# A change to a kernel

A Trainium2 kernel in Tile. Each change is traced through the code before it is run; then its result is given, and at the end why.

## The inputs

From the reference program:

~~~python
D_MODEL = 1024
BATCH = 1
SEQ = 256
DEPTH = 2
CHUNK = 64
SB_BLOCK = 128
EPS = 1e-6
GLA_HEADS = 4
GLA_HEAD_K = 64
GLA_HEAD_V = 128
GLA_DK = GLA_HEADS * GLA_HEAD_K
GLA_DV = GLA_HEADS * GLA_HEAD_V
GLA_GATE_RANK = 16
GLA_GATE_NORMALIZER = 16.0
SB_HEADS = 8
SB_HEAD_DIM = 64
SB_D = SB_HEADS * SB_HEAD_DIM
MIX_WIDTH = GLA_DV + SB_D
IN_WIDTH = 2 * GLA_DK + 2 * GLA_DV + GLA_GATE_RANK + 3 * SB_D
CONV_WIDTH = 31
D_FF = -(-8 * D_MODEL // (3 * 256)) * 256
N_EVEN = (DEPTH + 1) // 2
N_ODD = DEPTH // 2
DEPTH_2 = 1
RET_HEADS = 4
RET_QK_DIM = 256
RET_V_DIM = 256
RET_QK = RET_HEADS * RET_QK_DIM
RET_V = RET_HEADS * RET_V_DIM
POOL_WINDOWS = (2, 4, 8, 16)
POOL_GROUPS = 4
POOL_GROUP_DIM = 256
POOL_WIDTH = POOL_GROUPS * POOL_GROUP_DIM
N_BRANCH = 2
IN_WIDTH_2 = 2 * RET_QK + 2 * RET_V + POOL_WIDTH + N_BRANCH * D_MODEL
D_FF_2 = 2816
ROPE_BASE = 10000.0
NORM_EPS = 1e-6
FFN_RES_WEIGHT = 0.5
_drawn_inputs = setup_inputs
def setup_inputs(seed=0):
    out = dict(first_inputs(seed))
    for name, value in second_inputs(seed + 1).items():
        if name != "x":
            out[name + "_2"] = value
    return out
def setup_inputs(seed=0):
    import zlib
    import numpy as np
    out = dict(_drawn_inputs(seed))
    spreads = {}
    factors = {'hy_sb_q_norm': 4.607,
     'hy_sb_k_norm': 5.044,
     'cv_b_pw1': 5.343,
     'cv_ln_b': 5.667,
     'cv_b_pw2': 3.514,
     'norm_ffn1_2': 8.0,
     'norm_mix_2': 5.706,
     'gate_bias_2': 8.0,
     'pool_scale_2': 25.351,
     'norm_ffn2_2': 29.088,
     'norm_final_2': 8.269}
    for name, (base, spread) in spreads.items():
        noise = np.random.default_rng([zlib.crc32(name.encode()), seed]).standard_normal(out[name].shape)
        drawn = base * np.exp(spread * noise) if base else spread * noise
        out[name] = __import__('jax').numpy.asarray(drawn.astype(out[name].dtype))
    for name, factor in factors.items():
        out[name] = (out[name] * factor).astype(out[name].dtype)
    return out
~~~

## The kernel

This version passes the check below. Parts that the changes do not touch are left out, as marked.

~~~python
from contextlib import ExitStack
import numpy as np
import concourse.bass as bass
import concourse.tile as tile
from concourse import mybir
from concourse._compat import with_exitstack
F32 = mybir.dt.float32
F32R = mybir.dt.float32r
I32 = mybir.dt.int32
AF = mybir.ActivationFunctionType
ALU = mybir.AluOpType
PSUM = bass.MemoryType.PSUM
P = 128
T = 256
D = 1024
KT = D // P
DFF = 2816
NF = DFF // P
CW = 31
PAD = CW - 1
EPS = 1e-6
CH = 2048
POOL_WINDOWS = (2, 4, 8, 16)
NK = 272
KG_AT = 4
NRAW = 3
NPART = 14
PW = 512
VEC = {}
# ... lines 30 to 38 left out
NV = _at
CST = {}
# ... lines 41 to 44 left out
NCST = _at
# ... lines 46 to 55 left out
    def put(name, v):
        a, n = CST[name]
        c[:, a:a + n] = v
    put("ident", np.eye(P))
    put("ntri", -(i[:, None] > i[None, :]).astype(f))
    same = (i[:, None] // 64) == (i[None, :] // 64)
# ... lines 62 to 64 left out
    def put2(name, v):
        a, n = CST2[name]
        c2[:, a:a + n] = np.asarray(v).reshape(P, n)
    half = 128
# ... lines 69 to 75 left out
    same = (s_ // 64) == (t_ // 64)
# ... lines 77 to 93 left out
def two_blocks(ctx: ExitStack, tc, xT, wall, wkg, vec, cst, cst2, gate2, out):
    nc = tc.nc
    const = ctx.enter_context(tc.tile_pool(name="const", bufs=1))
    wraw = ctx.enter_context(tc.tile_pool(name="wraw", bufs=NRAW))
    whl = ctx.enter_context(tc.tile_pool(name="whl", bufs=NPART))
    big = ctx.enter_context(tc.tile_pool(name="big", bufs=20))
    tmp = ctx.enter_context(tc.tile_pool(name="tmp", bufs=2))
    hid = ctx.enter_context(tc.tile_pool(name="hid", bufs=4))
    pacc = ctx.enter_context(tc.tile_pool(name="pacc", bufs=1, space=PSUM))
    pwk = ctx.enter_context(tc.tile_pool(name="pwk", bufs=4, space=PSUM))
    ctx.enter_context(tc.manual_schedule())
    uid = [0]
    def nm(s):
        uid[0] += 1
        return f"{s}_{uid[0]}"
    BUFS = {"h": 5, "xs": 8, "keep": 4, "c2": 4, "big": 20}
    def b512(s, dt=F32, tag="big"):
        return big.tile([P, 512], dt, tag=tag, name=nm(s), bufs=BUFS[tag])
    def t512(s, dt=F32):
        return tmp.tile([P, 512], dt, tag="t512", name=nm(s), bufs=6)
    def t384(s, n=384):
        return tmp.tile([P, 384], F32, tag="t384", name=nm(s), bufs=6)[:, :n]
    def small(s, n, dt=F32):
        return tmp.tile([P, n], dt, tag=f"sm_{s}{n}", name=nm(s))
    def ps512(s):
        return pwk.tile([P, 512], F32, tag="wk", name=nm(s))
    def acc512(i):
        return pacc.tile([P, 512], F32, tag=f"acc{i}", name=nm(f"acc{i}"))
    def v3(ap, a):
        return ap.rearrange("p (a t) -> p a t", a=a)
    def half(i):
        return slice(i * T, i * T + T)
    def mm(o, a, b, start, stop, skip=False):
        nc.tensor.matmul(o, a, b, start=start, stop=stop, skip_group_check=skip)
    def lowpart(lo, x, hi):
        nc.vector.tensor_tensor(lo, x, hi.bitcast(F32), ALU.subtract)
    sides = []
    def side(g):
        sides.append(g)
    def tick(feed=None):
        for g in list(sides):
            if next(g, sides) is sides:
                sides.remove(g)
        if feed is None:
            feed = 4 if len(ws.out) - ws.taken < 6 else 3 if ws.extra else 2
        ws.feed(feed)
    class Weights:
        def __init__(self):
            self.chunks = []
            n = 0
            for i in range(wall.shape[0]):
                if i == KG_AT:
                    for j in range(2):
                        self.chunks.append((wkg[:, j * 4 * NK:(j + 1) * 4 * NK], NK))
                self.chunks.append((wall[i], PW))
            self.parts = [(c, j) for c in range(len(self.chunks)) for j in range(4)]
            self.raw, self.out, self.freed, self.taken = [], [], set(), 0
            self.ring, self.more, self.extra, self.cap, self.apart = [], [], 0, None, ()
            self.low = nc.vector
        def dma(self):
            src, w = self.chunks[len(self.raw)]
            raw = wraw.tile([P, CH], F32, tag="raw", name=nm("raw"))
            nc.sync.dma_start(raw[:, :4 * w], src)
            self.raw.append(raw)
        def room(self):
            n = len(self.out)
            return n < len(self.parts) and (n in self.apart or self.own() or self.lent())
        def own(self):
            return len(self.ring) < NPART or self.ring[-NPART] in self.freed
        def lent(self):
            return sum(i not in self.freed for i in self.more[-self.extra:]) < self.extra if self.extra else False
        def make(self):
            assert self.room(), len(self.out)
# ... lines 167 to 169 left out
            if len(self.out) not in self.apart and self.own():
                self.ring.append(len(self.out))
                hi, lo = (whl.tile([P, PW], F32R, tag=t, name=nm(t))[:, :w] for t in ("hi", "lo"))
            else:
                if len(self.out) not in self.apart:
                    self.more.append(len(self.out))
                hi, lo = (b512(t, F32R)[:, :w] for t in ("hi", "lo"))
            nc.scalar.activation(hi, raw, AF.Copy)
            self.low.tensor_tensor(lo, raw, hi.bitcast(F32), ALU.subtract)
            self.out.append((hi, lo))
            if j == 3 and len(self.raw) < len(self.chunks):
                self.dma()
        def feed(self, n):
            while n > 0 and self.room() and not (self.cap and len(self.out) >= self.cap):
                self.make()
                n -= 1
        def take(self, n=1):
            ids = list(range(self.taken, self.taken + n))
            self.taken += n
            while len(self.out) < self.taken:
                self.make()
            return ids
        def free(self, ids):
            self.freed.update(ids)
    ws = Weights()
    class Cols:
        def __init__(self, width=256, n=4):
            self.ids, self.w, self.n = [], width, n
        def at(self, k, c, n):
            per = KT // self.n
            while len(self.ids) <= k // per:
                self.ids += ws.take()
            hi, lo = ws.out[self.ids[k // per]]
            o = (k % per) * self.w + c
            return hi[:, o:o + n], lo[:, o:o + n]
        def free(self):
            ws.free(self.ids)
    xh = [None] * KT
    xl = [None] * KT
    def fm(o, ch, c, ks=range(KT), skip=False, first=True):
        for k in ks:
            wh, wl = ch.at(k, c, P)
            mm(o, wh, xh[k], first and k == 0, False, skip)
            mm(o, wh, xl[k], False, False, skip)
            mm(o, wl, xh[k], False, k == KT - 1, skip)
    def tm(o, ch, tt, n, ks=range(KT), skip=False, first=True):
        ts = slice(tt * P, tt * P + P)
        for k in ks:
            wh, wl = ch.at(k, 0, n)
            mm(o, xh[k][:, ts], wh, first and k == 0, False, skip)
            mm(o, xl[k][:, ts], wh, False, False, skip)
            mm(o, xh[k][:, ts], wl, False, k == KT - 1, skip)
    class KGemm:
        def __init__(self, order, rhs, done, tail=4, halves=None):
            self.acc, self.halves = None, halves
            self.order, self.rhs, self.done, self.tail = order, rhs, done, tail
            self.ids = {}
        def take(self, i):
            if i not in self.ids:
                self.ids[i] = ws.take(2)
        def one(self, i, d):
            if self.acc is None:
                self.acc = [acc512(b) for b in range(4)]
            self.take(i)
            wh, wl = ws.out[self.ids[i][d // 4]]
            h, l = self.rhs(self.order[i])
            o = self.acc[d // 2][:, half(d % 2)]
            cs = slice((d % 4) * P, (d % 4) * P + P)
            last = i == len(self.order) - 1
            mm(o, wh[:, cs], h, i == 0 and d % 2 == 0, False, True)
            mm(o, wh[:, cs], l, False, False, True)
            mm(o, wl[:, cs], h, False, last, True)
        def step(self, i):
            if i < len(self.order) - self.tail:
                for d in range(8):
                    self.one(i, d)
                ws.free(self.ids[i])
                tick()
        def finish(self):
            n = len(self.order)
            a = n - self.tail
            for b in range(2):
                for i in range(a, n - 1):
                    for d in (2 * b, 2 * b + 1):
                        self.one(i, d)
                tick(8 - len(ws.out) + ws.taken)
            for b in range(4):
                todo = [(i, d) for i in range(n - 1 if b < 2 else a, n) for d in (2 * b, 2 * b + 1)]
                if self.halves and b == 3:
                    todo.sort(key=lambda x: x[1])
                for i, d in todo:
                    self.one(i, d)
                    if self.halves and b == 3 and i == n - 1:
                        self.halves(d, self.acc[b])
                if self.halves and b == 3:
                    return
                if b % 2:
                    ws.free([self.ids[i][b // 2] for i in range(a, n)])
                self.done(b, self.acc[b])
                tick(8 - len(ws.out) + ws.taken)
        def run(self, late=0):
            for i in range(late):
                for d in range(6):
                    self.one(i, d)
            for i in range(late):
                for d in (6, 7):
                    self.one(i, d)
                ws.free(self.ids[i])
            if late:
                tick()
            for i in range(late, len(self.order) - self.tail):
                self.step(i)
            self.finish()
    vecs = const.tile([P, NV], F32, name="vecs")
    csts = const.tile([P, NCST], F32, name="csts")
    g2 = const.tile([17, 256], F32, name="g2")
    h = [b512(f"h{b}", tag="h") for b in range(4)]
    nc.sync.dma_start(h[0], xT[:, 0:512])
    nc.scalar.dma_start(vecs[:, :8], vec[:, :8])
    raw, src = wraw.tile([P, CH], F32, tag="raw", name=nm("raw")), ws.chunks[0][0]
    ws.raw.append(raw)
    for b in range(4):
        if b:
            nc.sync.dma_start(h[b], xT[:, b * 512:b * 512 + 512])
        nc.sync.dma_start(raw[:, b * 512:b * 512 + 512], src[:, b * 512:b * 512 + 512])
    for _ in range(NRAW - 1):
        ws.dma()
    nc.gpsimd.dma_start(csts, cst)
    nc.gpsimd.dma_start(g2, gate2)
    nc.gpsimd.dma_start(vecs[:, 8:], vec[:, 8:])
    ones = const.tile([P, P], F32, name="ones")
    nc.vector.memset(ones, 1.0)
    neg1 = const.tile([P, P], F32, name="neg1")
    nc.vector.memset(neg1, -1.0)
    nmean = const.tile([P, P], F32, name="nmean")
    nc.vector.memset(nmean, -4.0 / D)
    def vcol(name, i):
        a, n = VEC[name]
        return vecs[:, a + i:a + i + 1]
    def cs(name):
        a, n = CST[name]
        return csts[:, a:a + n]
    ident = cs("ident")
    def rsqrt(s, n, tag):
        t = small(tag, 9 * n)
# ... lines 315 to 325 left out
    def diagonal(col):
        dg = t384("rowdiag", T)
        for tt in range(2):
            nc.vector.tensor_scalar(dg[:, tt * P:tt * P + P], ident, col[:, tt:tt + 1], None, ALU.mult)
        return dg
    def rows_mm(dg):
        ps = ps512("rows")
        mm(ps[:, :T], ones, dg, True, True)
        return ps
    def row_tile():
        return tmp.tile([P, 1, T], F32, tag="rows", name=nm("rows"), bufs=4)
    class Norm:
        def __init__(self, gain):
            self.gain, self.acc, self.row, self.col = gain, None, None, None
        def high(self, b):
            a = b512("xh", F32R, "xs")
            for i in range(2):
                k = 2 * b + i
                nc.scalar.activation(a[:, half(i)], h[b][:, half(i)], AF.Copy, scale=vcol(self.gain, k))
                xh[k] = a[:, half(i)]
        def low(self, b):
            c = b512("xl", F32R, "xs")
            for i in range(2):
                k = 2 * b + i
                nc.vector.scalar_tensor_tensor(c[:, half(i)], h[b][:, half(i)], vcol(self.gain, k), xh[k].bitcast(F32), ALU.mult, ALU.subtract)
                xl[k] = c[:, half(i)]
        def squares(self, b):
            sq = t512("sq")
            nc.scalar.activation(sq, h[b], AF.Square)
            for i in range(2):
                if i or self.acc is not None:
                    n = t384("sqacc", T)
                    nc.vector.tensor_tensor(n, self.acc, sq[:, half(i)], ALU.add)
                    self.acc = n
                else:
                    self.acc = sq[:, :T]
        def cols(self, more=()):
            ps = ps512("ssq")
            parts = [self.acc, *more]
            for i, x in enumerate(parts):
                for tt in range(2):
                    mm(ps[:, tt:tt + 1], x[:, tt * P:tt * P + P], ones[:, 0:1], i == 0 and tt == 0, i == len(parts) - 1, True)
            s = small("ssq", 2)
            nc.vector.tensor_scalar(s, ps[:, 0:2], 1.0 / D, EPS, ALU.mult, ALU.add)
            self.col = rsqrt(s, 2, "n")
        def finish(self, before=2, wait=3):
            for _ in range(before):
                yield
            if self.col is None:
                self.cols()
            dg = diagonal(self.col)
            for _ in range(wait):
                yield
            ps = rows_mm(dg)
            r = row_tile()
            nc.scalar.activation(r[:, 0], ps[:, :T], AF.Copy)
            self.row = r
    def residual(norm, scale=1.0, bias=None):
        def done(b, acc):
            n = b512("h", tag="h")
            if bias is not None:
                for i in range(2):
                    s = half(i)
                    nc.vector.scalar_tensor_tensor(n[:, s], acc[:, s], vcol(bias, 2 * b + i), h[b][:, s], ALU.add, ALU.add)
            elif scale == 1.0:
                nc.vector.tensor_tensor(n, acc, h[b], ALU.add)
            else:
                nc.vector.scalar_tensor_tensor(n, acc, scale, h[b], ALU.mult, ALU.add)
            h[b] = n
            norm.high(b)
            if b:
                norm.low(b - 1)
            if b > 1:
                norm.squares(b - 2)
            if b == 3:
                norm.low(3)
                norm.squares(2)
                norm.squares(3)
        return done
    def bc(r, n):
        return r.to_broadcast([P, n, T])
    def ahead(outs, then):
        chs = []
        for _, ch, _, _ in outs:
            if ch not in chs:
                ch.at(KT - 1, 0, P)
                chs.append(ch)
        n = len(outs) // 2
        for ks in (range(0, 4), range(4, 6), range(6, KT)):
            for i in range(2):
                for o, ch, c, first in outs[n * i:n * i + n]:
                    fm(o, ch, c, ks, True, first)
                if i:
                    for ch in chs:
# ... lines 420 to 423 left out
    def ffn(norm, done, halves=None):
        hs = {}
        g = KGemm(list(range(NF)), lambda k: hs[k], done, halves=halves)
        def evac(f, ps):
            while norm.row is None:
                yield
            gu = t512("gu")
            nc.vector.tensor_tensor(v3(gu, 2), v3(ps, 2), bc(norm.row, 2), ALU.mult)
            sg = t384("sg", T)
            nc.scalar.activation(sg, gu[:, :T], AF.Silu)
            if f < NF - 1:
                yield
            hf = t384("hf", T)
            nc.vector.tensor_tensor(hf, sg, gu[:, T:], ALU.mult)
            a = hid.tile([P, PAD + T], F32R, tag="hidh", name=nm("hidh"))[:, :T]
            c = hid.tile([P, PAD + T], F32R, tag="hidl", name=nm("hidl"))[:, :T]
            nc.scalar.activation(a, hf, AF.Copy)
            lowpart(c, hf, a)
            hs[f] = (a, c)
        side(norm.finish())
        for f2 in range(NF // 2):
            gate, up = Cols(), Cols()
            if f2 == 0:
                ps = [acc512(0), acc512(1)]
                ahead([(ps[i][:, half(x)], ch, i * P, x == 0) for i in range(2) for x, ch in enumerate((gate, up))],
                      lambda: [side(evac(i, ps[i])) for i in range(2)])
                continue
            for i in range(2):
                f = 2 * f2 + i
                ps = ps512("gu")
                fm(ps[:, :T], gate, i * P)
                if i:
                    gate.free()
                tick()
                fm(ps[:, T:], up, i * P)
                if i:
                    up.free()
                side(evac(f, ps))
                tick()
                if f == 3:
                    g.step(0)
                if f > 2:
                    g.step(f - 2)
        g.finish()
    norm = Norm("mix_norm0")
# ... lines 469 to 473 left out
    def finish0():
        for b in range(4):
            norm.squares(b)
        yield
        norm.cols()
    side(finish0())
    def tokens(then, interleaved=False):
        ch, ps = Cols(), ps512("tm")
        if interleaved:
            for k in range(KT):
# ... lines 484 to 488 left out
            tick()
        else:
            tm(ps[:, half(0)], ch, 0, 256)
            tick()
# ... lines 493 to 496 left out
    def scaled(ps, dst, func=AF.Copy):
        for tt in range(2):
            nc.scalar.activation(dst[tt], ps[:, half(tt)], func, scale=norm.col[:, tt:tt + 1])
    sqk, ss, qk = [None] * 4, [small("ssq16", 16), small("ssk16", 16)], [None] * 4
    def sb_in(j):
        def then(ps):
            while norm.col is None:
                yield
            q = b512("sbq")
            scaled(ps, [q[:, :T], q[:, T:]])
            sq = t512("sbsq")
            nc.scalar.activation(sq, q, AF.Square)
            o = 8 * (j % 2)
            nc.vector.tensor_reduce(ss[j // 2][:, o:o + 8], sq.rearrange("p (g d) -> p g d", d=64), mybir.AxisListType.X, ALU.add)
            sqk[j] = q
            yield
# ... lines 513 to 515 left out
            if j == 1:
                nc.vector.tensor_scalar(sm, ss[0], 1.0, 64.0 * EPS, ALU.mult, ALU.add)
            else:
                nc.vector.tensor_scalar(sm, ss[1], 1.0 / 64, EPS, ALU.mult, ALU.add)
            rs = rsqrt(sm, 16, f"sb{j}")
            qn = []
            for x in (j - 1, j):
                n = t512("sbqn")
                nc.vector.tensor_tensor(
                    n.rearrange("p (g d) -> p g d", d=64), sqk[x].rearrange("p (g d) -> p g d", d=64),
                    rs[:, 8 * (x % 2):8 * (x % 2) + 8].rearrange("p (g o) -> p g o", o=1).to_broadcast([P, 8, 64]), ALU.mult)
                qn.append(n)
            yield
            for x in (j - 1, j):
                yield
                ps = ps512("sbT")
                for ft in range(2):
                    for tt in range(2):
                        a = ft * T + tt * P
                        nc.tensor.transpose(ps[:, a:a + P], qn[x % 2][:, tt * T + ft * P:tt * T + ft * P + P], ident)
                qf = b512("sbqf")
                nc.scalar.activation(qf, ps, AF.Copy, scale=vcol("q_norm" if j < 2 else "k_norm", 0))
                qk[x] = qf
        return then
# ... lines 540 to 545 left out
    def diag_blocks(x):
        d = x.rearrange("p (a b) -> p a b", b=128)[:, 0:3:2, :]
        nc.gpsimd.affine_select(out=d, in_=d, compare_op=ALU.is_ge, fill=0.0, base=-1, pattern=[[0, 2], [1, 128]], channel_multiplier=-1)
    def stick():
        while qk[3] is None:
            yield
        st, osp = {}, []
# ... lines 553 to 566 left out
        def logs(hd):
            z, l = st[hd]
            sp = t384("sbsp")
            nc.vector.scalar_tensor_tensor(sp, z[:, :384], 0.0, l, ALU.max, ALU.add)
            ls = t384("sbls")
            nc.vector.scalar_tensor_tensor(ls, z[:, :384], 0.0, l, ALU.min, ALU.subtract)
            diag_blocks(sp)
            st[hd] = (sp, ls)
        def weights(hd):
            sp, ls = st[hd]
            c = acc512(2)
            mm(c[:, 0:256], cs("ntri"), sp[:, 0:256], True, False)
            mm(c[:, 128:256], neg1, sp[:, 256:384], False, True)
            mm(c[:, 256:384], cs("ntri"), sp[:, 256:384], True, True)
            ar = t384("sbar")
            nc.vector.tensor_tensor(ar, c[:, :384], ls, ALU.add)
            w = t384("sbw")
            nc.scalar.activation(w, ar, AF.Exp)
            diag_blocks(w)
            st[hd] = w
        def values(hd):
# ... lines 588 to 590 left out
            o, w = st["o"], st.pop(hd)
            mm(o[r0:r0 + 64, 0:256], sv[0][:, hd * 64:hd * 64 + 64], w[:, 0:256], True, False)
            mm(o[r0:r0 + 64, 128:256], sv[1][:, hd * 64:hd * 64 + 64], w[:, 256:384], False, True)
            if r0:
                if pr % 2 == 0:
                    osp[:] = [b512("osbh", F32R, "keep"), b512("osbl", F32R, "keep")]
                oh, ol = (t[:, half(pr % 2)] for t in osp)
                nc.scalar.activation(oh, o[:, :T], AF.Copy)
                lowpart(ol, o[:, :T], oh)
                osb.append((oh, ol))
        for t in range(11):
            if t >= 3:
# ... lines 603 to 612 left out
    G = {}
# ... lines 614 to 616 left out
    def gla(kps):
# ... lines 618 to 625 left out
        nc.gpsimd.memset(glT, 1.0)
        ps = ps512("glT")
        for tt in range(2):
            mm(ps[:16, tt * P:tt * P + P], gl[:, tt * 16:tt * 16 + 16], ident, True, True)
        nc.scalar.activation(glT[:16], ps[:16, :T], AF.Copy)
        yield
        z = ps512("gz")
        for tt in range(2):
            mm(z[:, half(tt)], glT[:17, tt * P:tt * P + P], g2, True, True)
        a = t512("ga")
        nc.scalar.activation(a, z, AF.Abs)
        e = t512("ge")
        nc.scalar.activation(e, a, AF.Exp, scale=-1.0)
        l = t512("gl")
        nc.scalar.activation(l, e, AF.Ln, bias=1.0)
        la = b512("la")
        nc.vector.scalar_tensor_tensor(la, z, 0.0, l, ALU.min, ALU.subtract)
        yield
        dps = ps512("gd")
        for tt in range(2):
            mm(dps[:, half(tt)], cs("m16"), la[:, half(tt)], True, True)
        ed = t512("ged")
        nc.scalar.activation(ed, dps, AF.Exp)
        aps = ps512("gae")
        for ft in range(2):
            for tt in range(2):
                o = ft * 4 + tt * 2
                mm(aps[:, o:o + 2], la[:, tt * T + ft * P:tt * T + ft * P + P], cs("ind16"), True, True)
        ae = small("ae", 8)
        nc.scalar.activation(ae, aps[:, :8], AF.Exp)
# ... lines 656 to 661 left out
        for pr in range(2):
            u2 = [ps512("gu"), ps512("gu")]
            u = [u2[n % 2][:, (n // 2) * P:(n // 2) * P + P] for n in range(4)]
            for n in range(4):
# ... lines 666 to 672 left out
            for n in range(1, 4):
                nc.vector.scalar_tensor_tensor(s[:, n * P:n * P + P], s[:, n * P - P:n * P], ae[:, pr * 4 + n:pr * 4 + n + 1],
                                               u[n], ALU.mult, ALU.add)
            st.append(s)
            yield
        while "gq" not in G:
            yield
        gq = G["gq"]
        ops, ssg = [], small("ssg", 8)
        for tt in range(2):
            o2 = [ps512("go"), ps512("go")]
            for hd in range(4):
                pr, r0 = hd // 2, 64 * (hd % 2)
# ... lines 686 to 689 left out
            os_ = b512("gos")
            sq = t512("gsq")
            for x in range(2):
                nc.scalar.activation(v3(os_, 4)[:, x:4:2, :], v3(o2[x][:, :T], 2), AF.Copy)
                nc.scalar.activation(v3(sq, 4)[:, x:4:2, :], v3(o2[x][:, :T], 2), AF.Square)
            nc.vector.tensor_reduce(ssg[:, tt * 4:tt * 4 + 4], sq.rearrange("p (g d) -> p g d", d=P), mybir.AxisListType.X, ALU.add)
            ops.append(os_)
            yield
        smg = small("smg", 8)
# ... lines 699 to 707 left out
    for tt in range(2):
        ps = ps512("kg")
        tm(ps[:, :NK], ch, tt, NK)
        kps.append(ps)
        if tt == 0:
            tick()
# ... lines 714 to 716 left out
    def into(dst, j, count, func=AF.Copy):
        def then(ps):
            scaled(ps, [dst[tt][:, half(j)] for tt in range(2)], func)
            count[0] += 1
            yield
        return then
# ... lines 723 to 728 left out
    def gq_out(ps):
        gq = b512("gq")
        nc.vector.scalar_tensor_tensor(v3(gq, 2), v3(ps, 2), 0.125, bc(norm.row, 2), ALU.mult, ALU.mult)
        G["gq"] = gq
        yield
# ... lines 734 to 766 left out
    norm = Norm("ffn_norm0")
# ... lines 768 to 773 left out
    NPE = [16] * 4
    NMAX = max(NPE)
    M0WAIT = 4
    NFEED = 4
    w0 = VEC["w_dw"][0]
    wtap = vecs[:, w0:w0 + KT * CW].rearrange("p (c k) -> p c k", k=CW)[:, :, :NMAX]
    wdh = const.tile([P, KT, NMAX], F32R, name="wdh")
    wdl = const.tile([P, KT, NMAX], F32R, name="wdl")
    nc.scalar.activation(wdh, wtap, AF.Copy)
    lowpart(wdl, wtap, wdh)
    def diags(c, ds, pause):
        for q in range(0, NPE[c // 2], 4):
            n = min(4, NPE[c // 2] - q)
            tag = "xs" if c == 6 else "big"
            dh, dl = b512("diagh", F32R, tag), b512("diagl", F32R, tag)
            for t in range(n):
# ... lines 790 to 799 left out
    def more_diags(c, pause=0):
        ready[c] = []
        side(diags(c, ready[c], pause))
    def first_diags():
        for c in range(2):
            for _ in range(15):
                yield
            more_diags(c, 4)
    side(first_diags())
    nn = Norm("mix_norm1")
    ffn(norm, residual(nn))
    norm = nn
    nc.scalar.preload_act_table_set("sigmoid_and_others")
# ... lines 813 to 818 left out
    L = {"taps": 0, "joined": 0, "m0": False, "stats": 0}
    m0row = row_tile()
    sums = ps512("sums")
    queue = []
    def drain(us):
        while queue and us > 0:
            cost, fn = queue.pop(0)
            fn()
            us -= cost
    def unit(us):
        for _ in range(1):
            tick()
        drain(us - L.pop("spent", 0.0))
    def glu(c, ps):
        while norm.row is None:
            yield
        ag = t512("ag")
        nc.vector.tensor_tensor(v3(ag, 2), v3(ps, 2), bc(norm.row, 2), ALU.mult)
        sg = t384("sg", T)
# ... lines 838 to 843 left out
        a = hid.tile([P, PAD + T], F32R, tag="hidh", name=nm("uh"))
        l = hid.tile([P, PAD + T], F32R, tag="hidl", name=nm("ul"))
# ... lines 846 to 856 left out
    def tap(c, k):
        a = w0 + c * CW + k
        return vecs[:, a:a + 1]
    def chain(j):
        while L["taps"] < j or (j == 2 and not L["m0"]):
            yield
        L["taps"] += 1
        acc = [acc512(0), acc512(1)]
        def one(i, k):
            c = 2 * j + i
            u, o = U[c][0], acc[i][:, :T]
            x = u[:, k:k + T]
            if k == NPE[j] and j < 2:
                nc.vector.tensor_scalar(o, x, tap(c, k), vcol("b_dw", c), ALU.mult, ALU.add)
            elif k == CW - 1:
                nc.vector.scalar_tensor_tensor(v1[j][:, half(i)], x, tap(c, k), o, ALU.mult, ALU.add)
            else:
                nc.vector.scalar_tensor_tensor(o, x, tap(c, k), m0row[:, 0] if k == NPE[j] else o, ALU.mult, ALU.add)
        def last():
            side(join(j))
        v1[j] = t512("cv1")
        for k in range(NPE[j], CW):
            for i in range(2):
                queue.append((0.4, lambda i=i, k=k: one(i, k)))
        queue.append((0.0, last))
    def join(j):
        x = b512("cv", tag="keep")
        v[j] = x
        sq = t512("sq")
        for i in range(2):
            while 2 * j + (i if j == 3 else 1) not in cv:
                yield
            c, sl = 2 * j + i, half(i)
            if j < 2:
                nc.vector.tensor_tensor(x[:, sl], cv[c][:, sl], v1[j][:, sl], ALU.add)
            else:
                nc.vector.scalar_tensor_tensor(x[:, sl], cv[c][:, sl], vcol("b_dw", c), v1[j][:, sl], ALU.add, ALU.add)
            if j == 3:
                nc.scalar.activation(sq[:, sl], x[:, sl], AF.Square)
                if i == 0:
                    yield
        if j == 3:
            while L["stats"] < 3:
                yield
            for i in range(2):
                for n, src in enumerate((x, sq)):
                    for tt in range(2):
                        o = 2 * n + tt
                        mm(sums[:, o:o + 1], src[:, i * T + tt * P:i * T + tt * P + P], ones[:, 0:1], False, i == 1, True)
            L["stats"] += 1
            return
        L["joined"] += 1
        if j == 0:
            for _ in range(M0WAIT):
                yield
            ps = ps512("m0")
            for n in range(2):
                mm(ps[:, :T], nmean, x[:, half(n)], n == 0, n == 1)
            nc.scalar.activation(m0row[:, 0], ps[:, :T], AF.Copy)
            L["m0"] = True
        if j < 2:
            while not L["m0"]:
                yield
            nc.gpsimd.tensor_tensor(v3(x, 2), v3(x, 2), bc(m0row, 2), ALU.add)
        yield
        nc.scalar.activation(sq, x, AF.Square)
        yield
        while L["stats"] != j:
            yield
        for n, src in enumerate((x, sq)):
            if j == 0:
                tot[n] = row_tile()[:, 0]
                nc.gpsimd.tensor_tensor(tot[n][:, :T], src[:, :T], src[:, T:], ALU.add)
            else:
                for i in range(2):
                    nc.gpsimd.tensor_tensor(tot[n][:, :T], tot[n][:, :T], src[:, half(i)], ALU.add)
# ... lines 933 to 937 left out
        for n in range(2):
            for tt in range(2):
                o = 2 * n + tt
                mm(sums[:, o:o + 1], tot[n][:, tt * P:tt * P + P], ones[:, 0:1], o == 0, False, True)
    tot = {}
    def pe_taps(j):
        ps, npe = acc512(2 + j % 2), NPE[j]
        for i in range(2):
            c = 2 * j + i
            if c == KT - 1:
                ps = ps512("taps")
            o = ps[:, half(i)]
            ds = ready[c]
            u, a, l = U[c]
            for k in range(npe):
                dh, dl = ds[2 * (k // 4)], ds[2 * (k // 4) + 1]
                s = slice((k % 4) * P, (k % 4) * P + P)
                mm(o, dh[:, s], a[:, k:k + T], k == 0, False)
                mm(o, dh[:, s], l[:, k:k + T], False, False)
                mm(o, dl[:, s], a[:, k:k + T], False, k == npe - 1)
                if k == npe // 2 - 1:
                    unit(npe * 0.163)
# ... lines 960 to 964 left out
    for j in range(4):
        ca, cg = Cols(), Cols()
        if j == 0:
            ps = [acc512(0), acc512(1)]
            ahead([(ps[i][:, half(x)], ch, i * P, x == 0) for i in range(2) for x, ch in enumerate((ca, cg))],
                  lambda: [side(glu(i, ps[i])) for i in range(2)])
            continue
        for i in range(2):
            c = 2 * j + i
            ps = ps512("pw1")
            fm(ps[:, :T], ca, i * P)
            if i:
# ... lines 977 to 986 left out
        if j:
            pe_taps(j - 1)
    while 7 not in U:
        unit(1.0)
    pe_taps(3)
# ... lines 992 to 1004 left out
    def centre(k):
        if k < KT:
            centred[k] = t384("lnn", T)
            nc.vector.tensor_tensor(centred[k], v[k // 2][:, half(k % 2)], mrow[:, :T], ALU.subtract)
    def ln_out(k):
        n = t384("lnn2", T)
        nc.vector.tensor_tensor(n, centred[k], rrow[:, :T], ALU.mult)
        y = t384("lny", T)
        nc.scalar.activation(y, n, AF.Silu, bias=vcol("ln_b", k), scale=vcol("ln_g", k))
        if k % 2 == 0:
            yt[k // 2] = b512("yh", F32R), b512("yl", F32R)
        a, c = (x[:, half(k % 2)] for x in yt[k // 2])
        nc.scalar.activation(a, y, AF.Copy)
        ys[k] = y
        yy[k] = (a, c)
# ... lines 1020 to 1027 left out
    norm = Norm("ffn_norm1")
    KGemm(list(range(KT)), lambda k: yy[k], residual(norm, bias="b_pw2")).run()
    nn = Norm("norm_ffn1")
    ws.extra = 8
    ffn(norm, residual(nn))
    norm = nn
    nn = Norm("norm_mix")
    c2 = []
    def load_c2():
        t = b512("c2", tag="c2")
        i = len(c2)
        nc.gpsimd.dma_start(t, cst2[:, i * 512:i * 512 + 512])
        c2.append(t)
    for i in range(4):
        load_c2()
    ffn(norm, residual(nn, scale=0.5))
    norm = nn
    ws.extra = 0
    cosT, sinT = c2[0][:, 0:256], c2[0][:, 256:512]
    def c2cols(a, n):
        assert a // 512 == (a + n - 1) // 512
        return c2[a // 512][:, a % 512:a % 512 + n]
    def pieces(a, n):
        cut = min(n, (a // 512 + 1) * 512 - a)
        return [(x0, x1, c2cols(a + x0, x1 - x0)) for x0, x1 in ((0, cut), (cut, n)) if x1 > x0]
    rt = []
    def turn():
        while norm.row is None:
            yield
        rc, rsn = row_tile(), row_tile()
        rt[:] = [rc, rsn]
        nc.vector.tensor_tensor(rc[:, 0], norm.row[:, 0], cosT, ALU.mult)
        nc.vector.tensor_tensor(rsn[:, 0], norm.row[:, 0], sinT, ALU.mult)
        G["turn"] = True
# ... lines 1062 to 1064 left out
    def rope_out(j, ps):
        while "turn" not in G:
            yield
        m1, m2 = t512("rp1"), t512("rp2")
        nc.vector.tensor_tensor(v3(m1, 2), v3(ps, 2), bc(rt[0], 2), ALU.mult)
        nc.vector.tensor_tensor(v3(m2, 2), v3(ps, 2), bc(rt[1], 2), ALU.mult)
        yield
        o = b512("rope")
        nc.vector.tensor_tensor(o[:, :T], m1[:, :T], m2[:, T:], ALU.subtract)
        nc.vector.tensor_tensor(o[:, T:], m2[:, :T], m1[:, T:], ALU.add)
        rope[j] = o
    def features(then):
        ch, ps = Cols(), ps512("fm")
        for m in range(2):
            fm(ps[:, half(m)], ch, m * P)
            if m == 0:
                tick()
        ch.free()
        side(then(ps))
        tick()
    first = [(acc512(j), Cols()) for j in range(2)]
    ahead([(ps[:, half(m)], ch, m * P, m == 0) for ps, ch in first for m in range(2)],
          lambda: [side(rope_out(j, first[j][0])) for j in range(2)])
    for j in range(2, 8):
        features(lambda ps, j=j: rope_out(j, ps))
    def retain(hd):
        q, k, v = rope[hd], rope[4 + hd], rv[hd]
        s = ps512("rs")
        for dk in range(2):
            mm(s[:, :256], k[:, dk * T:dk * T + P], q[:, half(dk)], dk == 0, dk == 1)
# ... lines 1095 to 1099 left out
        yield
        o = ps512("ro")
        mm(o[:, :256], sd[:, 0:128], v[:, :256], True, True)
        mm(o[:, 256:], sd[:, 128:256], v[:, :256], True, False)
        mm(o[:, 256:], sd[:, 256:384], v[:, 256:], False, True)
        os_ = b512("ros")
        nc.scalar.activation(os_, o, AF.Copy)
        sq = t512("sq")
        nc.scalar.activation(sq, o, AF.Square)
        sr = small("sr", 2)
        nc.vector.tensor_reduce(sr, v3(sq, 2), mybir.AxisListType.X, ALU.add)
        yield
        sr2 = small("sr2", 2)
# ... lines 1113 to 1117 left out
    def rv_out(j, ps):
        v = b512("rv")
        scaled(ps, [v[:, :T], v[:, T:]])
        rv[j] = v
        yield
        side(retain(j))
    def ret_out(hd, ps):
        sg = t512("rsg")
        scaled(ps, [sg[:, :T], sg[:, T:]], AF.Silu)
        while hd not in rn:
            yield
        os_, r = rn[hd]
        og = t512("rog")
        for tt in range(2):
            sl = half(tt)
            nc.vector.scalar_tensor_tensor(og[:, sl], os_[:, sl], r[:, tt:tt + 1], sg[:, sl], ALU.mult, ALU.mult)
        yield
        ps = ps512("roT")
        for dv in range(2):
            for tt in range(2):
# ... lines 1138 to 1142 left out
        for i in range(2):
            rett.append((a[:, half(i)], c[:, half(i)]))
    for j in range(4):
        tokens(lambda ps, j=j: rv_out(j, ps))
    for hd in range(4):
        tokens(lambda ps, hd=hd: ret_out(hd, ps))
    gates = []
    def gate_out(j, ps):
        gr = t512("gr")
        nc.vector.tensor_tensor(v3(gr, 2), v3(ps, 2), bc(norm.row, 2), ALU.mult)
        gs = b512("gate")
        for m in range(2):
            nc.scalar.activation(gs[:, half(m)], gr[:, half(m)], AF.Sigmoid, bias=vcol("gate_bias", 2 * j + m))
        gates.append(gs)
        yield
    for j in range(4):
        features(lambda ps, j=j: gate_out(j, ps))
    m0 = [None] * 4
    def done0(b, acc):
        m0[b] = b512("m0", tag="keep")
        nc.vector.tensor_tensor(m0[b], acc, gates[b], ALU.mult)
    while len(rett) < 8 or len(gates) < 4:
        tick()
    ws.apart = range(ws.taken + 24, ws.taken + 28)
    KGemm(list(range(KT)), lambda k: rett[k], done0).run()
    pout, pw = [], []
    def pool_out(g, ps):
        p = t512("pt")
        scaled(ps, [p[:, :T], p[:, T:]])
        yield
        ps = ps512("pool")
        pc = pieces(CST2["band"][0] + g * 384, 384)
        cuts = []
        for x0, x1, d in pc:
            for y0, y1, tt in ((0, 256, 0), (256, 384, 1)):
                z0, z1 = max(x0, y0), min(x1, y1)
                if z1 > z0:
                    cuts.append((z0, z1, tt, d[:, z0 - x0:z1 - x0]))
        for ft in range(2):
            for n, (z0, z1, tt, d) in enumerate(cuts):
                o = ft * T - tt * P
                mm(ps[:, o + z0:o + z1], p[:, tt * T + ft * P:tt * T + ft * P + P], d, n == 0, n == len(cuts) - 1, True)
        x, y = t512("plh", F32R), t512("pll", F32R)
        nc.scalar.activation(x, ps, AF.Copy)
        lowpart(y, ps, x)
        yield
        while not pw:
            yield
        wh, wl = ws.out[pw[g]]
        ps = ps512("pmx")
        for m in range(2):
            o = ps[:, half(m)]
            for k in range(2):
                w0_ = k * 256 + m * P
                sl = half(k)
                mm(o, wh[:, w0_:w0_ + P], x[:, sl], k == 0, False)
                mm(o, wh[:, w0_:w0_ + P], y[:, sl], False, False)
                mm(o, wl[:, w0_:w0_ + P], x[:, sl], False, k == 1)
        ws.free([pw[g]])
        a, c = b512("poh", F32R), b512("pol", F32R)
        for m in range(2):
            sl = half(m)
            sc = vcol("pool_scale", 2 * g + m)
            nc.scalar.activation(a[:, sl], ps[:, sl], AF.Copy, scale=sc)
            nc.vector.scalar_tensor_tensor(c[:, sl], ps[:, sl], sc, a[:, sl].bitcast(F32), ALU.mult, ALU.subtract)
            pout.append((a[:, sl], c[:, sl]))
    for g in range(4):
        tokens(lambda ps, g=g: pool_out(g, ps))
        if g == 1:
            pw += ws.take(4)
    for j in range(4, 8):
        features(lambda ps, j=j: gate_out(j, ps))
    mg = {}
    def done1(b, acc):
        t = t512("mg1")
        nc.vector.tensor_tensor(t, acc, gates[4 + b], ALU.mult)
        u = t512("mg2")
        nc.vector.tensor_tensor(u, t, m0[b], ALU.add)
        a, c = b512("mgh", F32R), b512("mgl", F32R)
        nc.scalar.activation(a, u, AF.Copy)
        lowpart(c, u, a)
        for i in range(2):
            mg[2 * b + i] = (a[:, half(i)], c[:, half(i)])
    while len(pout) < 8 or len(gates) < 8:
        tick()
    KGemm(list(range(KT)), lambda k: pout[k], done1).run()
    norm = Norm("norm_ffn2")
    KGemm(list(range(KT)), lambda k: mg[k], residual(norm)).run(2)
    last, hg = Norm(None), []
    ws.extra = 8
    def gained(b, n, g, i):
        nc.scalar.activation(g[:, half(i)], n[:, half(i)], AF.Copy, scale=vcol("norm_final", 2 * b + i))
    def done(b, acc):
        n, g = b512("h", tag="h"), b512("hg")
        nc.vector.scalar_tensor_tensor(n, acc, 0.5, h[b], ALU.mult, ALU.add)
        h[b] = n
        last.squares(b)
        for i in range(2):
            gained(b, n, g, i)
        hg.append(g)
    ends = []
    def halves(d, acc):
        i = d % 2
        if i == 0:
            ends[:] = [b512("h", tag="h"), t512("sq"), b512("hg")]
        n, sq, g = ends
        nc.vector.scalar_tensor_tensor(n[:, half(i)], acc[:, half(i)], 0.5, h[3][:, half(i)], ALU.mult, ALU.add)
        nc.scalar.activation(sq[:, half(i)], n[:, half(i)], AF.Square)
        gained(3, n, g, i)
        if i:
            hg.append(g)
    ffn(norm, done, halves)
    last.cols([ends[1][:, half(i)] for i in range(2)])
    ps = rows_mm(diagonal(last.col))
    frow = ps[:, :T].rearrange("p (a t) -> p a t", a=1)
    for b in range(4):
        o = b512("out")
        nc.vector.tensor_tensor(v3(o, 2), v3(hg[b], 2), bc(frow, 2), ALU.mult)
        (nc.sync, nc.scalar)[b % 2].dma_start(out[:, b * 512:b * 512 + 512], o)
def lay_out(a):
    f = np.float32
    chunks = []
    def cols(w, c0):
        chunks.append(w[:, c0:c0 + 256].reshape(KT, P, 256).transpose(1, 0, 2).reshape(P, CH))
    def rowsof(w, order=None):
        k = w.reshape(-1, P, D)
        order = range(len(k)) if order is None else order
        order = list(order)
        for i in range(0, len(order), 2):
            chunks.append(k[order[i:i + 2]].transpose(1, 0, 2).reshape(P, CH))
    def ffn(g, u, d):
        dk = d.reshape(NF, P, D)
        nd = 0
        for f2 in range(NF // 2):
            cols(g, f2 * 256)
            cols(u, f2 * 256)
            while nd // 2 <= f2 - 1:
                chunks.append(dk[nd:nd + 2].transpose(1, 0, 2).reshape(P, CH))
                nd += 2
        while nd < NF:
            chunks.append(dk[nd:nd + 2].transpose(1, 0, 2).reshape(P, CH))
            nd += 2
    w = a["hy_w_in"][0]
    for c0 in (1552, 1808, 2064, 2320, 2576, 2832, 512, 768, 0, 1024, 1280):
        cols(w, c0)
    kg = np.concatenate([w[:, 256:512], w[:, 1536:1552]], axis=1)
    wkg = np.ascontiguousarray(kg.reshape(KT, P, 272).transpose(1, 0, 2).reshape(P, KT * 272))
    rowsof(a["hy_w_out"][0], [4, 5, 6, 7, 0, 1, 2, 3])
    ffn(a["ffn_w_gate"][0], a["ffn_w_up"][0], a["ffn_w_down"][0])
    w = a["cv_w_pw1"][0]
    for j in range(4):
        cols(w, 256 * j)
        cols(w, D + 256 * j)
    rowsof(a["cv_w_pw2"][0])
    ffn(a["ffn_w_gate"][1], a["ffn_w_up"][1], a["ffn_w_down"][1])
    w = a["ffn1_w_in_2"][0]
    ffn(w[:, :DFF], w[:, DFF:], a["ffn1_w_out_2"][0])
    w = a["w_in_2"][0]
    for j in range(12):
        cols(w, 256 * j)
    for j in (12, 13, 14, 15, 20, 21, 22, 23):
        cols(w, 256 * j)
    rowsof(a["w_ret_up_2"][0])
    pool = a["pool_w_2"][0].reshape(4, 2, P, 256).transpose(2, 0, 1, 3).reshape(P, CH)
    for j in (16, 17, None, 18, 19, 24, 25, 26, 27):
        if j is None:
            chunks.append(pool)
        else:
            cols(w, 256 * j)
    rowsof(a["w_pool_up_2"][0])
    rowsof(a["w_out_2"][0])
    w = a["ffn2_w_in_2"][0]
    ffn(w[:, :DFF], w[:, DFF:], a["ffn2_w_out_2"][0])
    wall = np.stack(chunks)
    vec = np.zeros((P, NV), f)
    def put(name, v):
        c, n = VEC[name]
        vec[:, c:c + n] = v
    def col(v):
        return v.reshape(-1, P).T
# ... lines 1323 to 1337 left out
    put("q_norm", np.tile(a["hy_sb_q_norm"][0], 2)[:, None])
    put("k_norm", np.tile(a["hy_sb_k_norm"][0], 2)[:, None])
# ... lines 1340 to 1344 left out
def kernel(**inputs):
    import concourse.bacc as _bacc
    from concourse.bass_utils import run_bass_kernel_spmd as _run
    arrays = lay_out({k: np.asarray(v) for k, v in inputs.items()})
    nc = _bacc.Bacc("TRN2", target_bir_lowering=False, num_devices=1)
    args = {
        name: nc.dram_tensor(f"in_{name}", a.shape, mybir.dt.from_np(a.dtype), kind="ExternalInput").ap()
        for name, a in arrays.items()
    }
    out = nc.dram_tensor("out_0", (P, KT * T), F32, kind="ExternalOutput").ap()
# ... lines 1355 to 1360 left out
~~~

## The check

Each version is built for the chip and then run in the instruction-level simulator with its race detector on. The run must end, and the outputs must be finite and agree with the reference within bounds. A version can fail by a data race, a semaphore race, a deadlock, NaN or inf, wrong values, a read of memory that it has not written, or a refusal by the build. The simulator fills memory that was never written with NaN and refuses most reads of bytes that still belong to an earlier tile. Tile gives a tile its slot at its first write; tiles of one tag take their slots in the order in which the code first writes them, while other ready work may be reordered; a deadlock over slots is found when the kernel is built.

## Change 1, to the kernel above

~~~diff
--- before.py
+++ after.py
@@ -221,7 +221,7 @@
             mm(o, xh[k][:, ts], wl, False, k == KT - 1, skip)
     class KGemm:
         def __init__(self, order, rhs, done, tail=4, halves=None):
-            self.acc, self.halves = None, halves
+            self.acc, self.halves, self.rest = None, halves, None
             self.order, self.rhs, self.done, self.tail = order, rhs, done, tail
             self.ids = {}
         def take(self, i):
@@ -233,10 +233,12 @@
             self.take(i)
             wh, wl = ws.out[self.ids[i][d // 4]]
             h, l = self.rhs(self.order[i])
-            o = self.acc[d // 2][:, half(d % 2)]
+            o, first = self.acc[d // 2][:, half(d % 2)], i == 0 and d % 2 == 0
+            if d == 7 and self.rest is not None:
+                o, first = self.rest[:, :T], i == len(self.order) - self.tail
             cs = slice((d % 4) * P, (d % 4) * P + P)
             last = i == len(self.order) - 1
-            mm(o, wh[:, cs], h, i == 0 and d % 2 == 0, False, True)
+            mm(o, wh[:, cs], h, first, False, True)
             mm(o, wh[:, cs], l, False, False, True)
             mm(o, wl[:, cs], h, False, last, True)
         def step(self, i):
@@ -248,21 +250,24 @@
         def finish(self):
             n = len(self.order)
             a = n - self.tail
+            if self.halves:
+                self.halves[0](self.acc[3])
+                self.rest = ps512("rest")
             for b in range(2):
                 for i in range(a, n - 1):
                     for d in (2 * b, 2 * b + 1):
                         self.one(i, d)
                 tick(8 - len(ws.out) + ws.taken)
             for b in range(4):
-                todo = [(i, d) for i in range(n - 1 if b < 2 else a, n) for d in (2 * b, 2 * b + 1)]
-                if self.halves and b == 3:
-                    todo.sort(key=lambda x: x[1])
-                for i, d in todo:
-                    self.one(i, d)
-                    if self.halves and b == 3 and i == n - 1:
-                        self.halves(d, self.acc[b])
-                if self.halves and b == 3:
+                if b == 3 and self.halves:
+                    for d in (6, 7):
+                        for i in range(a, n):
+                            self.one(i, d)
+                        self.halves[d - 5](self.rest if d == 7 else self.acc[3])
                     return
+                for i in range(n - 1 if b < 2 else a, n):
+                    for d in (2 * b, 2 * b + 1):
+                        self.one(i, d)
                 if b % 2:
                     ws.free([self.ids[i][b // 2] for i in range(a, n)])
                 self.done(b, self.acc[b])
@@ -1240,19 +1245,16 @@
         for i in range(2):
             gained(b, n, g, i)
         hg.append(g)
-    ends = []
-    def halves(d, acc):
-        i = d % 2
-        if i == 0:
-            ends[:] = [b512("h", tag="h"), t512("sq"), b512("hg")]
-        n, sq, g = ends
-        nc.vector.scalar_tensor_tensor(n[:, half(i)], acc[:, half(i)], 0.5, h[3][:, half(i)], ALU.mult, ALU.add)
-        nc.scalar.activation(sq[:, half(i)], n[:, half(i)], AF.Square)
-        gained(3, n, g, i)
-        if i:
-            hg.append(g)
-    ffn(norm, done, halves)
-    last.cols([ends[1][:, half(i)] for i in range(2)])
+    n3, sq3, g3 = b512("h", tag="h"), b512("sq3"), b512("hg")
+    def split(acc):
+        nc.vector.scalar_tensor_tensor(n3[:, half(1)], acc[:, half(1)], 0.5, h[3][:, half(1)], ALU.mult, ALU.add)
+    def end(i, o, old):
+        nc.vector.scalar_tensor_tensor(n3[:, half(i)], o, 0.5, old, ALU.mult, ALU.add)
+        nc.scalar.activation(sq3[:, half(i)], n3[:, half(i)], AF.Square)
+        gained(3, n3, g3, i)
+    ffn(norm, done, (split, lambda acc: end(0, acc[:, :T], h[3][:, :T]), lambda acc: end(1, acc[:, :T], n3[:, half(1)])))
+    hg.append(g3)
+    last.cols([sq3[:, half(i)] for i in range(2)])
     ps = rows_mm(diagonal(last.col))
     frow = ps[:, :T].rearrange("p (a t) -> p a t", a=1)
     for b in range(4):
~~~

### Trace

1. The hunks, in order.
 - `KGemm.__init__`: adds the field `self.rest`, initially None.
 - `one`: the destination and start flag become `o, first`. For `d == 7` with `rest` set, the output is `self.rest[:, :T]`, started at `i == len(self.order) - self.tail`.
 - `finish`, top: with `halves`, calls `halves[0](self.acc[3])`, then takes `ps512("rest")` (PSUM tag `wk`, 4 slots).
 - `finish`, loop: for `b == 3` with `halves`, runs d = 6 over i = a..n-1 and calls `halves[1]`, then does d = 7 and calls `halves[2]`. The sort is gone.
 - End of program: `n3` (tag `h`, 5 slots), `sq3` (tag `big`, 20 slots, formerly `t512`) and `g3` (tag `big`) are named before `ffn`. `split` and `end` replace `halves`.

2. Start flags and coverage. Here n = NF = 22, tail = 4, a = 18. `step` only works for `i < 18`. In `ffn`, `g.step(0)` and `g.step(1)` run at f = 3, `g.step(f - 2)` for f = 10 is step 8, and f = 19 gives step 17; f = 20 and 21 call steps 18 and 19, which the guard turns into nothing. So before `finish`, output d = 7 holds products 0..17 in `acc[3][:, half(1)]`. In `finish`, `rest` receives i = 18, 19, 20, 21, with `first` true at 18 and the stop at 21. The early loop `for b in range(2)` touches only d = 0..3, so no d = 7 product is lost or done twice. The split sum is complete.

3. Does starting `rest` clear the bits of another group? `rest` is its own `wk` tile, padded to a bank, and the Trainium skill's PSUM page says a first matmul clears bits only over the bank it writes. `acc[3]` half 0 keeps its bits and continues from i = 18 with start False. In `acc[3]` the start was at d = 6, i = 0, and d = 7 then overwrote cleared columns. The arithmetic closes.

4. Is the middle-of-group read legal? `split` reads `acc[:, half(1)]` on VectorE after matmuls that never set stop on those columns. The PSUM page allows a synchronised read of a partial sum, and these matmuls pass `skip_group_check` as True. Tile orders the read against matmuls in that bank on both sides, since same-bank accesses by two engines are serialised. The operands are one PSUM tensor, one SBUF tensor and an immediate, written to SBUF; that is legal. No race appears here.

5. The `wk` slots. After `rest` is requested, its first write is at d = 7. The `evac` generators already own their `gu` tiles, and the norm row of this `ffn` was produced before their first step. The next `wk` tiles are `ssq` from `last.cols` and `rows`. Four slots carry this, and `rest` is released after `end(1, ...)`.

6. Values in `end`. `end(0)` takes `h[3][:, :T]`; `done` is not called for b = 3, so `h[3]` is still the old residual. `end(1)` computes 0.5·rest + `n3[:, half(1)]`, where `n3` half 1 already holds 0.5·acc + `h[3]`. It writes over its own input at identical addresses, element for element. The result equals 0.5·(both parts) + `h[3]`. `hg.append(g3)` follows `ffn`, so `hg` is in order 0, 1, 2, 3. `sq3` halves are both written before `last.cols`. The formula is right.

7. The `h` slots: does the earlier first write of `n3` still fit? `BUFS = {"h": 5, ...}`. On entry to the last `ffn`, `h[0]`..`h[3]` are the four tiles written by `residual(norm)` in the preceding `KGemm`. Call them H0..H3. Older `h` tiles have had their last readers, so exactly one slot is free.
 The `b512("h", tag="h")` for `n3` sits before `ffn`, but a slot is given at first write. That write is in `split`:
 `nc.vector.scalar_tensor_tensor(n3[:, half(1)], acc[:, half(1)], 0.5, h[3][:, half(1)], ...)`
 It is issued at the top of `finish`, before any `done`. It takes the fifth slot. Occupied: H0, H1, H2, H3, n3.

8. The next `h` tile is in `done(0, acc)`:
 `n, g = b512("h", tag="h"), b512("hg")`, then
 `nc.vector.scalar_tensor_tensor(n, acc, 0.5, h[b], ALU.mult, ALU.add)`.
 This first write of `n` needs a sixth slot or a release. Each of the five holders must be asked when it goes:
 - H0 is read by this very instruction, so it cannot be released before it.
 - H1 is last read by `done(1)`, whose own first write of an `h` tile comes after this one in tag order.
 - H2 is last read by `done(2)`, likewise later.
 - H3 is read by `split` and again by `end(0)`, `h[3][:, :T]`, after `done(2)`.
 - n3 is read in `end(1)` and by `gained(3, n3, g3, i)`, later still.
 No holder can leave before `n` is written.

9. Can reordering free one? Tiles of one tag are first written in code order, so `n` of `done(0)` stands in front of the `n` of `done(1)` and `done(2)`; H1 and H2 wait behind it. `split` also precedes `done(0)` in the code: `self.halves[0](self.acc[3])` comes before both loops of `finish`. `n3` therefore cannot be placed after `n`. Could H0 be finished sooner through a different reader? `norm.high`, `norm.low` and `norm.squares` read it during the previous GEMM, but the residual read in `done(0)` remains its last use, and that read belongs to the blocked instruction.

10. A count against the old order, to test the five slots. Before: H0..H3 plus `n` of `done(0)` made five, then H0 left; `n` of `done(1)` took its place, H1 left, and so on. The `ends` tile was first written after `done(2)`, when H0..H2 and earlier new tiles had come free. Five was exactly the need of a one-ahead rotation. The change adds a long-lived sixth holder across that rotation: H0..H3, n3 and `n` are all needed at once.

11. Remaining places. `sq3` and `g3` are written first in `end(0)`, near the close, where `big` also holds three `hg` tiles and lent weight pairs; their exact total depends on which weight parts are lent, and by then the slot fault of step 8 has already been met. Other `KGemm` users pass no `halves`, so their loops have the old order and `rest` stays None. The unseen parts of `ahead` and `make` do not touch tag `h` in any printed line and do not alter the count.

12. Weighing. Accumulation, flags, PSUM reads and values close. The certain fault is the `h` pool: the write of `n` in `done(0)` waits for a slot whose release depends on that write or on later ones. It holds on every schedule, and a slot deadlock is found at build time. The forecast is a deadlock.

Verdict before the run: it deadlocks (chance of passing: 3 in 100).

### Result

The version deadlocked.

~~~text
DeadlockException: Deadlock detected!
Tile h_3116_16788 (needed by I-16790, InstTensorScalarPtr from kernel.py::1242) is waiting for a slot of tag 'h' of pool 'big' (bufs=5); all of that tag's slots are held by h_2666_14315, h_2668_14326, h_2673_14362, h_2678_14398, h_2694_14433.
If the tiles on a line above must be live at the same time, raise bufs= for their tag or give some of them another tag.
  line 1357, in kernel: with tile.TileContext(nc) as tc:
~~~

## Trying a fix

Step 8 found it: h_3116_16788 is the n of done(0), h_2694_14433 is n3, and the other four holders are H0 to H3, against bufs=5. Tag keep is empty after done1; it can take n3 and also sq3, the new twenty-first claim on big.

~~~diff
--- before.py
+++ after.py
@@ -1246,5 +1246,5 @@
             gained(b, n, g, i)
         hg.append(g)
-    n3, sq3, g3 = b512("h", tag="h"), b512("sq3"), b512("hg")
+    n3, sq3, g3 = b512("h", tag="keep"), b512("sq3", tag="keep"), b512("hg")
     def split(acc):
         nc.vector.scalar_tensor_tensor(n3[:, half(1)], acc[:, half(1)], 0.5, h[3][:, half(1)], ALU.mult, ALU.add)
~~~

H0 to H3 and one new n fit the five h slots, and each done releases its old tile. In keep, the four m0 tiles end with done1, so n3 and sq3 take two of four slots and no SBUF is added. Tag big returns to at most sixteen lent tiles and four hg tiles. The remaining risk is the partial-sum read in split, which the deadlock hid; the dependencies on its bank make it likely to hold. Chance of passing: 88 in 100.

The patched version passed the check.

The pass confirms that `h` was the fault and that five slots suffice once `n3` is in `keep`; it was not run on a chip. The patch cures it and keeps the split. Moving `sq3` was not tested alone, so its need is unproven. "At most sixteen lent tiles and four hg tiles" leaves out the four later tiles of `b512("out")`. Raising `BUFS["h"]` to 6 would need 2 KiB more per partition; that was not tried.

## Why change 1 failed

The rule is that a slot is given at a tile's first write, in code order within a tag; it comes from the stated check. A first write that is itself the last reader of one holder can never start when the last reads of all the other holders are kept behind it, as they were in the order that was built. Before the change, the `ends` tile was first written after `done(2)`, so the rotation never needed more than five.

On a chip. The build stops while the instructions are being ordered, so no program exists and nothing reaches a chip.

The trace in hindsight. Steps 7 and 8 decided it and hold. Step 9 does not ask about H3: its last read, in `end(0)`, needs no new `h` slot, so the order within the tag alone does not keep that read behind `done(0)`; `tc.manual_schedule()` does, since each engine issues its instructions in the order written, so "It holds on every schedule" in step 12 is right for this kernel, though step 9 does not show it. In the order that was built H3 was still held, as the five holders in the message show. Step 11 left the `big` total open, since it depends on lent weight parts; the deadlock does not settle it. The patched version moves `sq3` to `keep` and leaves `g3` in `big`, so `g3` there is borne out, while `sq3` in `big` was not run to the end. The arithmetic of `rest` and `split` in steps 2 to 6 is unchanged in the patched version, whose pass in the simulator supports it.

To carry over. When a change moves a tile's first write ahead of a loop that rotates tiles of the same tag, count that tag's slots at each first write in the loop, with the moved tile held until its last use.
